# A change to a kernel

A Trainium2 kernel in raw Bass. Each change is traced through the code before it is run; then its result is given, and at the end why.

## The inputs

From the reference program:

~~~python
D_MODEL = 2048
BATCH = 1
SEQ = 256
DEPTH = 1
PLE_DIM = 256
MIX_WIDTH = D_MODEL
LRU_WIDTH = MIX_WIDTH // 2
LRU_BLOCKS = 16
LRU_BLOCK_DIM = LRU_WIDTH // LRU_BLOCKS
CONV_WIDTH = 4
LRU_C = 8.0
HEAD_DIM = 64
N_HEADS = (MIX_WIDTH - LRU_WIDTH) // HEAD_DIM
N_KV = 4
HEADS_PER_KV = N_HEADS // N_KV
KV_W = N_KV * HEAD_DIM
CMP_LEN = 32
CMP_STRIDE = 16
CMP_HIDDEN = 256
SEL_BLOCK = 64
N_SELECT = 16
N_LOCAL_FORCED = 2
WINDOW = 512
Q_BLOCK = 128
SEL_Q_CHUNK = 32
N_BUCKETS = 32
MAX_DISTANCE = 128
D_FF = 4 * D_MODEL
NORM_EPS = 1e-6
NEG_INF = -1e30
FORCE_SCORE = 1e4
IN_SIZES = (LRU_WIDTH, LRU_WIDTH, N_HEADS * HEAD_DIM, KV_W, KV_W, KV_W, KV_W, KV_W, KV_W, 3 * N_HEADS)
IN_DIM = sum(IN_SIZES)
SPLIT_POINTS = tuple(int(v) for v in np.cumsum(IN_SIZES)[:-1])
DEPTH_2 = 2
CTX_LEN = 256
GRID_W = 64
D_MIX = D_MODEL
ATT_WIDTH = D_MIX // 2
POOL_WIDTH = D_MIX // 4
CONV_WIDTH_2 = D_MIX - ATT_WIDTH - POOL_WIDTH
ATT_HEADS = 8
ATT_HD = ATT_WIDTH // (2 * ATT_HEADS)
def setup_inputs(seed=0):
    out = dict(first_inputs(seed))
    for name, value in second_inputs(seed + 1).items():
        if name != "x":
            out[name + "_2"] = value
    return out
def setup_inputs(seed=0):
    import zlib
    import numpy as np
    out = dict(_drawn_inputs(seed))
    spreads = {}
    factors = {'lru_ba': 8.0,
     'lru_bx': 8.0,
     'cmp_pe_k': 5.624,
     'b_mod_2': 5.995,
     'norm_g_2': 6.825,
     'lambda_q1_2': 8.0,
     'lambda_k1_2': 7.837,
     'lambda_q2_2': 64.0,
     'lambda_k2_2': 64.0,
     'subln_g_2': 22.844,
     'pool_scale_2': 8.0,
     'b_dw_2': 55.855,
     'conv_ln_g_2': 39.476,
     'conv_ln_b_2': 64.0}
    for name, (base, spread) in spreads.items():
        noise = np.random.default_rng([zlib.crc32(name.encode()), seed]).standard_normal(out[name].shape)
        drawn = base * np.exp(spread * noise) if base else spread * noise
        out[name] = jnp.asarray(drawn.astype(out[name].dtype))
    for name, factor in factors.items():
        out[name] = (out[name] * factor).astype(out[name].dtype)
    return out
~~~

## The kernel

This version passes the check below. Parts that the changes do not touch are left out, as marked.

~~~python
from contextlib import ExitStack
import numpy as np
import concourse.bass as bass
from concourse import mybir
F32 = mybir.dt.float32
F32R = mybir.dt.float32r
ALU = mybir.AluOpType
ACT = mybir.ActivationFunctionType
AX = mybir.AxisListType
P = 128
SEQ = 256
TB = SEQ // P
D = 2048
KT = D // P
CH = 512
UK = 4
UPC = KT // UK
# ... lines 18 to 20 left out
GATES = 48
# ... lines 22 to 29 left out
MODCH = 3 * D // CH
MODSS = 2 * D // CH
# ... lines 32 to 37 left out
MODB = [(0, MODSS + i) for i in range(MODCH - MODSS)] + [(1, i) for i in range(MODCH)]
VEC_TILES = 5
C_MIXPRE, C_MLPPRE, C_GLRU, C_GNSA, C_NG2, C_CONVW, C_CONVB, C_LAM = 0, 16, 32, 40, 48, 80, 112, 120
C_BA, C_BX, C_PSCALE, C_BDW, C_LNG, C_LNB, C_C, C_CCTX = 128, 136, 144, 152, 160, 168, 176, 192
C_BMOD, C_PEK, C_PEV = 256, 352, 368
C_DW = 384
# ... lines 44 to 49 stand in the diff
    n = 255 - np.arange(CH)
    pos = np.maximum(n, 0)
    large = 16 + (np.log(np.maximum(pos, 1).astype(np.float32) / np.float32(16)) / np.float32(np.log(8.0))
                  * np.float32(16)).astype(np.int32)
# ... lines 54 to 61 left out
    for half, p in enumerate((t // 64, t % 64)):
        ang = p.astype(np.float32)[:, None] * inv[None, :]
        cos[:, 32 * half:32 * half + 32] = np.concatenate([np.cos(ang)] * 2, 1)
        sin[:, 32 * half:32 * half + 32] = np.concatenate([-np.sin(ang), np.sin(ang)], 1)
    rcount = np.zeros((4, SEQ), np.float32)
    for g, w in enumerate((2, 4, 8, 16)):
# ... lines 68 to 73 left out
def build(nc, I, out):
    ctx = ExitStack()
    with ctx:
# ... lines 77 to 91 left out
        ones = sb("ones", [P, P])
# ... lines 93 to 97 left out
        stat = sb("stat", [P, 16])
# ... lines 99 to 111 left out
        with region(0) as st:
            h = sb("h", [P, TB, D], F32, st)
            raw = sb("raw", [P, UPC, UK, CH], F32, st)
            ax_hi = sb("ax_hi", [P, KT, SEQ], F32R, st)
            ax_lo = sb("ax_lo", [P, KT, SEQ], F32R, st)
# ... lines 117 to 138 left out
        with region(AY) as st:
# ... lines 140 to 147 left out
            with ExitStack() as st2_:
# ... lines 149 to 152 left out
                thT = sb("thT", [P, 8, SEQ], F32, st2_)
# ... lines 154 to 170 left out
        zgT = modp_a[0:GATES, 0:SEQ]
# ... lines 172 to 261 left out
        with region(182272) as st:
            modp_b = sb("modp_b", [P, CH], F32, st)[:, :]
# ... lines 264 to 289 left out
        ps = ctx.enter_context(nc.psum_tensor("ps", [P, 8, CH], F32))
# ... lines 291 to 320 left out
        BY = {ph.name: ph for ph in PH}
# ... lines 322 to 340 left out
        for sm in (1, 0):
            PREPS.append(dict(
                name=f"m2_1{sm}", src=(h, xa)[sm], kt=KT, rms=True, mat=eye, xn=xa,
                junk=(zst[:, 0].rearrange("p a b -> p (a b)"), W1.e[:, :, :, :].rearrange("p a b c -> p (a b c)"))[sm],
                hi=(ax_hi, ay_hi)[sm], lo=(ax_lo, ay_lo)[sm], off=0, tmp=tmp,
                scale=lambda k, sm=sm: modc[:, 1, sm, 1, k:k + 1], shift=lambda k, sm=sm: modc[:, 1, sm, 0, k:k + 1], units=0))
        t, nr, nt = 0, 0, 0
        for pr in PREPS:
            pr["t0"], pr["r0"], pr["n0"] = t, nr, nt
            t += pr["kt"] // 2
            nt += pr["kt"] // 2 if pr["tmp"] is not None else 0
# ... lines 352 to 355 left out
        def steps(name):
            return range(PR[name]["kt"] // 2)
        class Unit:
            def __init__(self, ph, i, u, r, s, p, a):
# ... lines 360 to 366 stand in the diff
                ph = BY[name]
                k = done.get(name, 0)
                done[name] = k + 1
                if ph.split and k % UPC == 0:
                    a_ += 2
                out_.append(Unit(ph, k // UPC, k % UPC, r_, s_ if ph.split else None, None if ph.split else p_, a_))
                s_, p_ = s_ + (1 if ph.split else 0), p_ + (0 if ph.split else 1)
            return out_
        order = []
        for n in range(37):
            order += ["in1" if n < 36 else "in1g"] + ["mod0"] * sum(at.count(n) for at in MOD0_AT)
# ... lines 378 to 384 stand in the diff
        HAND = laid(order)
        SPLIT = [x for x in HAND if x.s is not None]
        def of(name):
            return [x for x in HAND if x.ph.name == name]
        IN1, MOD0, CTX0, CMP, PP = of("in1") + of("in1g"), of("mod0"), of("in2_0c"), of("cmp"), of("pp")
        MOD1 = of("mod1")
        OUT1, MLP, GATE, X0 = of("out1"), of("mlp"), of("gate"), of("in2_0x")
# ... lines 392 to 395 left out
        ROWS = [m_ for m_, (l, col) in enumerate(MODB) if col >= MODSS]
        COLS = [m_ for m_, (l, col) in enumerate(MODB) if col < MODSS]
        def before(those, m_):
            return len([i for i in those if i < m_])
        def chunk(xs, i):
            return xs[UPC * i:UPC * i + UPC]
# ... lines 402 to 411 left out
        def half(x, b):
            return x.a + b, (x.a + b) % 3
# ... lines 414 to 426 left out
        raw_in = [sem(f"raw_in{i}") for i in range(UPC)]
        plain_used = sem("plain_used")
        hi_ready, lo_ready = sem("hi_ready"), sem("lo_ready")
        unit_used = sem("unit_used")
        half_done, half_out = sem("half_done"), sem("half_out")
# ... lines 432 to 438 left out
        const_in, ones_set = sem("const_in"), sem("ones_set")
# ... lines 440 to 453 left out
        def wcols(ph, i):
            if isinstance(i, int):
                return slice(ph.col0 + i * CH, ph.col0 + i * CH + ph.width)
            return bass.ds(i * CH + ph.col0, CH)
# ... lines 458 to 470 left out
        def ev(name):
            if name not in one_shot:
                one_shot[name] = sem(name)
            return one_shot[name]
# ... lines 475 to 515 left out
        def _(sp):
            sp.dma_start(eye[:, :], I["k_eye"]).then_inc(ev("x_in0"), 16)
            sp.dma_start(h[:, :, 0:CH], x_rows[:, :, 0:CH]).then_inc(ev("x_in0"), 16)
            for n, x in enumerate(HAND):
# ... lines 520 to 527 stand in the diff
                        sp.dma_start(dst, src).then_inc(const_in, 16)
                if n >= UPC:
                    prev = HAND[n - UPC]
                    if prev.s is not None:
# ... lines 532 to 538 stand in the diff
                elif x.ph.name == "in1g":
                    sp.dma_start(used(raw[:, x.slot], x).rearrange("p (k n) -> p k n", n=GATES), x.ph.w[:, :, wcols(x.ph, 0)])\
                      .then_inc(raw_in[x.slot], 16)
                elif x.ph.kind == "pp":
                    sp.dma_start(raw[:, x.slot, 0:2, :], I["ple_proj"][0].rearrange("(k p) n -> p k n", p=P)[
                        :, :, x.u * CH:x.u * CH + CH]).then_inc(raw_in[x.slot], 16)
                elif x.ph.kind == "modb":
                    l, col = MODB[x.i]
                    sp.dma_start(raw[:, x.slot], w_mod[l][:, UK * x.u:UK * x.u + UK, col * CH:col * CH + CH])\
                      .then_inc(raw_in[x.slot], 16)
                elif x.ph.name == "mlp":
# ... lines 550 to 554 left out
                    sp.dma_start(raw[:, x.slot], src).then_inc(raw_in[x.slot], 16)
                else:
                    sp.dma_start(raw[:, x.slot], x.ph.w[:, UK * x.k:UK * x.k + UK, wcols(x.ph, x.col)])\
                      .then_inc(raw_in[x.slot], 16)
            for n, (b, c_) in enumerate(((0, slice(0, CH)), (0, slice(CH, 3 * CH)), (0, slice(3 * CH, D)), (1, slice(3 * CH, D)))):
                sp.wait_ge(ev("fin_ready"), n + 1)
                sp.dma_start(out[0, b * P:b * P + P, c_], h[:, b, c_]).then_inc(ev("out_done"), 16)
            sp.wait_ge(ev("out_done"), 16 * 5)
        @block.tensor
        def _(pe):
            mm = nc.tensor.matmul
            def prep(name, groups=None):
                for g in groups or steps(name):
                    pr, g, n = group(name, g)
                    if pr["rms"] and g == 0 and "late" not in pr:
                        pe.wait_ge(xn_ready, 2 * pr["r0"] + 2)
                    if n >= 4:
                        pe.wait_ge(a_lo, n - 3)
                    for k in range(2):
                        for b in range(TB):
                            src = pr["xn"][:, b, (2 * g + k) * P:(2 * g + k) * P + P]
                            dst = ps[:, 4 + n % 4, (k * TB + b) * P:(k * TB + b + 1) * P]
                            if pr["mat"] is eye:
                                ins = nc.tensor.transpose(dst, src, eye[:, :])
                            else:
                                ins = mm(dst, src, flip[:, :], start=True, stop=True)
# ... lines 581 to 587 stand in the diff
                    if b == 0:
                        pe.wait_ge(lo_ready, 2 * x.s + kh + 1)
                    if x.u == 0 and a >= 3 and kh == 0:
                        pe.wait_ge(half_out, a - 2)
                    if i == 2 and middle is not None:
                        middle()
                    tt = slice(b * P, b * P + P)
                    dst = ps[:, bank, :]
                    for k in range(2 * kh, 2 * kh + 2):
                        kk, nth = UK * x.k + k, UK * x.u + k
                        mm(dst, hi_[:, kk, tt], whi[:, x.s % 2, k, :], start=(nth == 0), stop=False)
                        mm(dst, hi_[:, kk, tt], wlo[:, x.s % 2, k, :], start=False, stop=False)
                        ins = mm(dst, lo_[:, kk, tt], whi[:, x.s % 2, k, :], start=False, stop=(nth == KT - 1))
                    if x.u == UPC - 1 and (b, kh) == (0, 1):
                        ins.then_inc(half_done, 1)
                    if b == 1:
                        ins.then_inc(unit_used, 1)
            def gates_unit(x, A):
                pe.wait_ge(lo_ready, 2 * x.s + 2)
                pe.wait_ge(half_out, x.a - 1)
# ... lines 608 to 611 left out
                for k in range(KT):
                    c_ = slice(k * w, k * w + w)
# ... lines 614 to 617 left out
                ins.then_inc(unit_used, 2)
            def mod_products(y, bank):
                pe.wait_ge(raw_in[y.slot], y.landed)
                for k in range(UK):
                    ins = mm(ps[32 * k:32 * k + 32, bank, :], cvec[:, UK * y.u + k, :], raw[:, y.slot, k],
                             start=(y.u == 0), stop=(y.u == UPC - 1))
                ins.then_inc(plain_used, 1)
            def mod_columns(modp, bank):
                for j in range(4):
                    ins = mm(ps[:, bank, 2 * j:2 * j + 2], modp[:, j * P:j * P + P], sel[:, :], start=True, stop=True)
                ins.then_inc(ev("modc_sum"), 1)
            AX_, AY_ = (ax_hi, ax_lo), (ay_hi, ay_lo)
# ... lines 630 to 637 stand in the diff
                prep("mix1", range(4, 8))
                yield 1
                pe.wait_ge(const_in, 16 * N_VEC)
                pe.wait_ge(ev("vec_cols"), 1)
# ... lines 642 to 650 left out
            def lru():
                for src, chunks, slot in ((zu, 2, 9), (zg, 4, 17)):
                    yield slot
                    pe.wait_ge(ev("vec_cols"), 4)
                    pe.wait_ge(half_out, 2 * chunks)
# ... lines 656 to 674 left out
                pe.wait_ge(ones_set, 3)
                pe.wait_ge(ev("lru_sig"), 16)
                for j in range(8):
                    if j % 4 == 0:
                        pe.wait_ge(ev("lru_ysq"), j // 4 + 1)
                    ins = mm(ps[:, 4, 0:SEQ], ones[:, :], aT[:, j, :], start=(j == 0), stop=(j == 7))
# ... lines 681 to 683 left out
                prep("m2_01", range(0, 2))
                yield 35
                prep("m2_01", range(2, 4))
                yield 36
                prep("m2_01", range(4, 8))
            early, beside = Beside(vectors()), Beside(lru())
            for n, x in enumerate(IN1):
                if n < UPC:
                    pe.wait_ge(a_lo, PR["mix1"]["t0"] + 2 * (n + 1))
                done = [m_ for m_, at in enumerate(MOD0_AT) if n == at[3] + 1]
# ... lines 694 to 703 stand in the diff
                        if y.p == 0:
                            pe.wait_ge(ev("cvec_ready"), 1)
                        elif y.u == 0:
                            pe.wait_ge(ev("modc_set"), y.i)
                        mod_products(y, 3)
                beside(n)
            def nsa():
                yield 0
                pe.wait_ge(half_out, 20)
                pe.wait_ge(ev("modc_set"), MODSS)
                pe.wait_ge(a_lo, PR["m2_01"]["t0"] + 8)
                for b in range(TB):
                    ins = nc.tensor.transpose(ps[:, 7, b * GATES:b * GATES + GATES], zgT[:, b * P:b * P + P], eye[0:GATES, 0:GATES])
# ... lines 717 to 740 left out
                for x in CMP:
# ... lines 742 to 745 left out
                    pe.wait_ge(raw_in[x.slot], x.landed)
# ... lines 747 to 959 left out
            for n, x in enumerate(MLP):
                q, j = x.i // 8, x.i % 8
                if x.u == 2 and 1 <= j <= 4:
                    turn(x, j - 1)
                if x.i == 0:
                    pe.wait_ge(a_lo, PR["mlp"]["t0"] + 2 * (x.u + 1))
# ... lines 966 to 979 stand in the diff
                    else:
                        mm(ps[0:2, 3, :], sel[:, :], modp_b, start=True, stop=True).then_inc(ev("modc_sum"), 1)
                beside(n)
                if n == 120:
# ... lines 984 to 989 left out
            def heads(l, W, xs):
                at = {n: (l + (n in SHARED)) * k for n, k in TOTAL.items()}
                end = lambda p: chunk(xs, p)[0].a + 2
                for n in range(54):
                    yield n + 1
                    if n - 3 in S_AT:
# ... lines 996 to 999 left out
                        if j % 8 == 0:
                            pe.wait_ge(half_out, end((AT_V0, AT_V1)[j // 8]))
# ... lines 1002 to 1019 left out
            def mixing(l, W, xs):
                at = {n: (l + (n in SHARED)) * k for n, k in TOTAL.items()}
                end = lambda p: chunk(xs, p)[0].a + 2
                for n in range(54):
# ... lines 1024 to 1031 left out
                    if n == 12:
                        pe.wait_ge(half_out, end(AT_U))
# ... lines 1034 to 1050 left out
                    if n in TURNS:
# ... lines 1052 to 1057 left out
                        elif src == "c":
                            pe.wait_ge(half_out, chunk(CTX1, i // 2)[0].a + 2)
# ... lines 1060 to 1089 left out
                    if n in (46, 47):
                        pe.wait_ge(half_out, end((AT_GP, AT_GC)[n - 46]))
# ... lines 1092 to 1124 left out
            def small(i):
                y = PP[i]
                pe.wait_ge(raw_in[y.slot], y.landed)
# ... lines 1128 to 1134 left out
            mix0, mix1 = Beside(mixing(0, W0, X0)), Beside(mixing(1, W1, X1))
            heads0, heads1 = Beside(heads(0, W0, X0)), Beside(heads(1, W1, X1))
            for n, x in enumerate(REST):
# ... lines 1138 to 1147 left out
                if x in O0[0:UPC] + O1[0:UPC]:
                    pe.wait_ge(ev("yT_lo"), 7 * (x in O1) + (7 if x.u == UPC - 1 else 5))
# ... lines 1150 to 1163 left out
        def _(act):
# ... lines 1165 to 1176 left out
            def prep(name, groups=None):
                for g in groups or steps(name):
                    pr, g, n = group(name, g)
                    if pr["units"] and g == 0:
                        act.wait_ge(unit_used, 2 * pr["units"])
                    k = pr["off"] + 2 * g
                    if pr["tmp"] is None:
                        act.wait_ge(t_psum, n + 1)
                        src = ps[:, 4 + n % 4, :].rearrange("p (k t) -> p k t", k=2)
                        if pr["scale"] is None:
                            ins = A(pr["hi"][:, k:k + 2, :], src, ACT.Copy)
                        else:
                            for k_ in range(2):
                                ins = A(pr["hi"][:, k + k_, :], src[:, k_], ACT.Copy, scale=pr["scale"](2 * g + k_))
                        ins.then_inc(a_hi, 1)
                        continue
# ... lines 1193 to 1200 stand in the diff
            def root(n):
                act.wait_ge(ev("rms_sum"), n + 1)
                A(rinv[:, n, :], rinv[:, n, :], ACT.Sqrt, bias=epsc[:, 0:1], scale=1.0 / D).then_inc(ev("rms_root"), 1)
            def mod_part(m_, y, modp, bank):
                act.wait_ge(plain_used, y.p + 1)
                if m_:
                    act.wait_ge(ev("modc_sum"), m_)
                A(modp, ps[:, bank, :], ACT.Copy).then_inc(ev("modp_in"), 1)
            def mod_row(m_):
                k = before(ROWS, m_)
                act.wait_ge(ev("modc_sum"), MODSS + m_ + 1)
                if k >= 2:
                    act.wait_ge(mod_out[k % 2], 16 * (k // 2))
                A(modst_b[:, k % 2, :], ps[0:2, 3, :], ACT.Copy).then_inc(ev("mod_row"), 1)
            act.dma_start(vmix[:, :], rows(I["norm_mix_pre"][0])).then_inc(ev("x_in0"), 16)
# ... lines 1216 to 1221 stand in the diff
            prep("mix1", range(2, 4))
            hand_split(IN1[1])
            prep("mix1", range(4, 8))
            halves = [slice(0, 4), slice(4, 8)]
            def lru():
# ... lines 1227 to 1235 left out
                for hf in range(2):
                    yield 18 + 2 * hf
                    for i, (dst, b0, cb) in enumerate(((rT, 4, C_BA), (igT, 6, C_BX))):
# ... lines 1239 to 1251 left out
                for hf, hs in enumerate(halves):
                    yield 24 + hf
                    act.wait_ge(ev("lru_q"), hf + 1)
                    A(thT[:, hs, :], thT[:, hs, :], ACT.Sqrt).then_inc(ev("lru_sqrt"), 1)
                for hf, hs in enumerate(halves):
                    yield 27 + 2 * hf
                    act.wait_ge(ev("lru_y"), hf + 1)
                    A(aT[:, hs, :], xc[:, hs, :], ACT.Square).then_inc(ev("lru_ysq"), 1)
# ... lines 1260 to 1269 left out
            def early():
# ... lines 1271 to 1273 left out
                act.wait_ge(ones_set, 4)
# ... lines 1275 to 1277 left out
                act.wait_ge(ones_set, 5)
# ... lines 1279 to 1302 left out
            act.wait_ge(half_out, 18)
            def nsa():
                yield 0
                for b in range(TB):
                    for i, src in enumerate((0, 1, 2, 4)):
                        A(kdup[b][:, 4 * i:4 * i + 4, 0, :], k4(b, src), ACT.Copy).then_inc(ev("nsa_dup"), 1)
                yield 1
                act.wait_ge(unit_used, 2 * IN1[-1].s + 2)
                for hs in halves:
                    A(ax_hi[:, hs, :], thT[:, hs, :], ACT.Copy).then_inc(ev("lru_hi"), 1)
                yield 3
                act.wait_ge(ev("nsa_gr"), 2)
                A(gsig[:, :, :], ps[:, 7, 0:TB * GATES].rearrange("p (b n) -> p b n", b=TB), ACT.Sigmoid).then_inc(ev("nsa_gs"), 1)
# ... lines 1316 to 1320 left out
                for n in range(len(BATCH) + 3):
# ... lines 1322 to 1335 left out
                    if 2 <= n < len(BATCH) + 2:
# ... lines 1337 to 1342 left out
                        if att == 0:
                            A(PT[0:NCMP, 0:4, :].rearrange("p a b -> p (a b)"), ps[0:NCMP, 5, :], ACT.Copy).then_inc(ev("S_PT"), 1)
# ... lines 1345 to 1356 left out
            def squares(xs, i, n):
                for b in range(TB):
                    a, bank = half(chunk(xs, i)[0], b)
                    act.wait_ge(unit_used, 2 * chunk(xs, i)[3].s + 2) if b else act.wait_ge(half_done, a // 2 + 1)
# ... lines 1361 to 1378 left out
            def hT_part(c):
                act.wait_ge(hT_psum, c + 1)
                act.wait_ge(unit_used, 2 * MLP[32 * (c // 4)].s)
                A(ay_hi[:, UK * (c % 4):UK * (c % 4) + UK, :].rearrange("p (a b) c -> p a (b c)", b=2), ps[:, 4:6, :],
                  ACT.Copy).then_inc(hT_hi, 1)
            def down_squares(i):
                for b in range(TB):
                    act.wait_ge(half_out, chunk(MLP, 28 + i)[0].a + b + 1)
# ... lines 1387 to 1391 left out
            def context():
# ... lines 1393 to 1395 left out
                for n in range(5, 128):
# ... lines 1397 to 1414 left out
                    if n in C_TURNS:
                        m_ = C_TURNS.index(n)
                        act.wait_ge(ev("e_T"), 3 + m_)
                        A(cqk[:, m_ % 4 // 2, 2 * (m_ % 2):2 * (m_ % 2) + 2, :], pair(6), ACT.Copy).then_inc(ev("e_c"), 1)
# ... lines 1419 to 1427 left out
                    if n - 3 in S_CTX:
# ... lines 1429 to 1432 left out
                        A(caT[:, :], ps[:, 7, 0:SEQ], ACT.Copy).then_inc(ev("d_aTc"), 1)
# ... lines 1434 to 1466 left out
                    if n == 112:
                        act.wait_ge(ev("c_poolo"), 2)
                        A(ax_hi[:, 8:12, :], cgpr[:, :, :], ACT.Copy).then_inc(ev("e_hi"), 1)
                        act.wait_ge(ev("c_y"), 2)
                        A(ax_hi[:, 12:16, :], cgcT[:, :, :], ACT.Copy).then_inc(ev("e_hi"), 1)
                    if n in (113, 117):
                        act.wait_ge(ev("d_yT"), (n - 109) // 4)
                        for i in range(2):
                            hd = n - 113 + 2 * i
                            A(ax_hi[:, hd:hd + 2, :], pair(6 + i), ACT.Copy, scale=csub[:, 0:1]).then_inc(ev("e_hi"), 1)
            beside = Beside(context())
            for n, x in enumerate(MLP):
                if n >= 2:
                    hand_split(x)
# ... lines 1481 to 1490 stand in the diff
                for b in range(TB):
                    a, bank = half(chunk(GATE, i)[0], b)
                    act.wait_ge(unit_used, 2 * chunk(GATE, i)[3].s + 2) if b else act.wait_ge(half_done, a // 2 + 1)
                    if i >= 2:
                        act.wait_ge(gate_mul, 2 * (i - 2) + b + 1)
                    A(zst[:, i % 2, b], ps[:, bank, :], ACT.Sigmoid).then_inc(half_out, 1)
            def mixing(l, W, xs):
                at = {n: (l + (n in SHARED)) * k for n, k in TOTAL.items()}
                for n in range(54):
                    yield n
                    if n == 8:
                        act.wait_ge(half_out, chunk(CTX1, 3)[0].a + 2) if l else act.wait_ge(ev("kv_in"), 32)
                        A(W.vc[:, :, :], vcr[:, :, :], ACT.Copy).then_inc(ev("d_in"), 1)
# ... lines 1504 to 1515 left out
                    if n in TURNS:
# ... lines 1517 to 1523 left out
                        A(dst, pair(7), ACT.Copy).then_inc(ev("d_Tc"), 1)
# ... lines 1525 to 1540 left out
                    if n - 2 in S_AT:
# ... lines 1542 to 1545 left out
                        A(W.aT[:, j % 2, :], ps[:, 5, :], ACT.Copy).then_inc(ev("d_aTc"), 1)
# ... lines 1547 to 1572 left out
                    if n == 48:
                        act.wait_ge(ev("c_poolo"), at["c_poolo"] + 2)
                        A(W.hi[:, 8:12, :], gpr[:, :, :], ACT.Copy).then_inc(ev("y_hi"), 1)
                    if n in (49, 50):
                        i = n - 49
                        act.wait_ge(ev("c_y"), at["c_y"] + i + 1)
                        A(W.hi[:, 12 + 2 * i:14 + 2 * i, :], W.gcT[:, 2 * i:2 * i + 2, :], ACT.Copy).then_inc(ev("y_hi"), 1)
# ... lines 1580 to 1585 left out
            def rows_out(xs, i, dst, f=ACT.Copy):
                for b in range(TB):
                    a, bank = half(chunk(xs, i)[0], b)
                    if i == 0 and b == 0:
                        act.wait_ge(half_out, a)
                    act.wait_ge(unit_used, 2 * chunk(xs, i)[3].s + 2) if b else act.wait_ge(half_done, a // 2 + 1)
                    A(dst[:, b, :], ps[:, bank, :], f).then_inc(half_out, 1)
# ... lines 1593 to 1606 left out
            mix0, mix1 = Beside(mixing(0, W0, X0)), Beside(mixing(1, W1, X1))
# ... lines 1608 to 1656 left out
        def _(dve):
# ... lines 1658 to 1667 left out
            def prep(name, groups=None):
                for g in groups or steps(name):
                    pr, g, n = group(name, g)
                    if pr["tmp"] is None:
                        dve.wait_ge(a_hi, n + 1)
                        k = pr["off"] + 2 * g
                        src = ps[:, 4 + n % 4, :].rearrange("p (k t) -> p k t", k=2)
                        if pr["scale"] is None:
                            ins = V.tensor_tensor(pr["lo"][:, k:k + 2, :], src, f32v(pr["hi"][:, k:k + 2, :]), ALU.subtract)
                        else:
                            for k_ in range(2):
                                ins = V.scalar_tensor_tensor(out=pr["lo"][:, k + k_, :], in0=src[:, k_], scalar=pr["scale"](2 * g + k_),
                                                             in1=f32v(pr["hi"][:, k + k_, :]), op0=ALU.mult, op1=ALU.subtract)
                        ins.then_inc(a_lo, 1)
                        continue
                    dve.wait_ge(t_psum, n + 1)
                    if n >= 4:
                        dve.wait_ge(a_lo, n - 3)
                    for k in range(2):
                        kk = 2 * g + k
                        src = ps[:, 4 + n % 4, k * SEQ:k * SEQ + SEQ]
                        if pr["shift"] is None:
                            ins = V.tensor_scalar(pr["tmp"][:, n % 4, k], src, pr["scale"](kk), None, ALU.mult)
                        else:
                            ins = V.tensor_scalar(pr["tmp"][:, n % 4, k], src, pr["scale"](kk), pr["shift"](kk), ALU.mult, ALU.add)
                    ins.then_inc(t_tmp, 1)
# ... lines 1694 to 1716 left out
            halves = [slice(0, 4), slice(4, 8)]
            def lru():
                yield 5
                dve.wait_ge(a_lo, PR["mix1"]["t0"] + 8)
# ... lines 1721 to 1771 left out
                for hf, hs in enumerate(halves):
# ... lines 1773 to 1779 left out
                    V.tensor_tensor(xc[:, hs, :], rT[:, hs, :], gT[:, hs, :], ALU.mult).then_inc(ev("lru_y"), 1)
# ... lines 1781 to 1794 left out
            def keep(j):
                for b in range(TB):
                    a = 2 * j + b
                    dve.wait_ge(unit_used, 8 * j + 8) if b else dve.wait_ge(half_done, j + 1)
                    V.tensor_scalar(kept(j)[:, b], ps[:, a % 3, :], rinv[:, 5, b:b + 1], None, ALU.mult).then_inc(half_out, 1)
            def early():
                yield 1
                for b in range(TB):
                    dve.wait_ge(rms_ready, b + 1)
                    V.reciprocal(rinv[:, 5, b:b + 1], stat[:, 2 + b:3 + b]).then_inc(xn_ready, 1)
# ... lines 1805 to 1821 left out
            def mod_set(l, m_, count):
                bm = cols[:, C_BMOD + 48 * l:C_BMOD + 48 * l + 2 * KT]
                dve.wait_ge(ev("modc_sum"), count)
                k0 = 4 * (m_ % 4)
                for sm in range(2):
                    col = ps[:, 3, sm:8:2]
                    if m_ < 4:
                        ins = V.tensor_tensor(modc[:, l, sm, 0, k0:k0 + 4], col, bm[:, k0:k0 + 4], ALU.add)
                    else:
                        link(V.scalar_tensor_tensor(out=modc[:, l, sm, 1, k0:k0 + 4], in0=col, scalar=1.0,
                                                    in1=bm[:, KT + k0:KT + k0 + 4], op0=ALU.add, op1=ALU.add))
                        ins = V.tensor_tensor(modc[:, l, sm, 1, k0:k0 + 4], modc[:, l, sm, 1, k0:k0 + 4],
                                              cols[:, C_NG2 + KT * l + k0:C_NG2 + KT * l + k0 + 4], ALU.mult)
                ins.then_inc(ev("modc_set"), 1)
            def mod_columns():
                for m_ in range(MODSS):
                    yield MOD0_AT[m_][3] + 1
                    mod_set(0, m_, m_ + 1)
            steps_ = [Beside(early()), Beside(mod_columns()), Beside(lru())]
# ... lines 1841 to 1851 stand in the diff
                for b in range(TB):
                    ins = V.tensor_scalar(zgt[:, b, :], ps[:, 7, b * GATES:b * GATES + GATES], rinv[:, 5, b:b + 1], None, ALU.mult)
                ins.then_inc(ev("zgt_in"), 1)
                for b in range(TB):
                    for i, src in enumerate((0, 1, 2, 4)):
                        V.tensor_copy(kdup[b][:, 4 * i:4 * i + 4, 1, :], zkv[:, b, src].rearrange("p (g d) -> p g d", d=64))\
                            .then_inc(ev("nsa_dup2"), 1)
                dve.wait_ge(ev("nsa_qT"), 1)
                dve.wait_ge(a_lo, PR["m2_01"]["t0"] + 8)
# ... lines 1861 to 1876 stand in the diff
                            for e in range(2):
                                rows = slice(64 * e, 64 * e + 64)
                                kt_ = kT[rows, 4 * kv:4 * kv + 4, e:SEQ]
                                src = bass.AP(kt_.tensor, kt_.offset, [list(kt_.ap[0]), [2, 16], [SEQ, 4], [16, NCMP]])
# ... lines 1881 to 1936 left out
            def evacuated(xs, i, b):
                x = chunk(xs, i)
                dve.wait_ge(unit_used, 2 * x[3].s + 2) if b else dve.wait_ge(half_done, x[0].a // 2 + 1)
                return ps[:, half(x[0], b)[1], :]
            def to_memory(xs, i):
# ... lines 1942 to 1944 left out
                for b in range(TB):
                    stage_ = zsc[:, zi % 2, b] if xs is CTX0 else zst[:, zi % 2, b]
                    V.tensor_copy(stage_, evacuated(xs, i, b)).then_inc(half_out, 1)
# ... lines 1948 to 1953 left out
            def gained(i):
                if i == 0:
                    dve.wait_ge(ev("gb_in"), 16)
                for b in range(TB):
                    src = evacuated(OUT1, i, b)
                    dve.wait_ge(ev("post_sq"), 2 * i + b + 1)
                    V.tensor_tensor(yb[:, b, i * CH:i * CH + CH], src, gain[0][:, i * CH:i * CH + CH], ALU.mult).then_inc(half_out, 1)
# ... lines 1961 to 1985 left out
            def hT_part(c):
                dve.wait_ge(hT_hi, c + 1)
                V.tensor_tensor(ay_lo[:, UK * (c % 4):UK * (c % 4) + UK, :].rearrange("p (a b) c -> p a (b c)", b=2), ps[:, 4:6, :],
                                f32v(ay_hi[:, UK * (c % 4):UK * (c % 4) + UK, :]).rearrange("p (a b) c -> p a (b c)", b=2),
                                ALU.subtract).then_inc(hT_lo, 1)
            def evac_mlp(i):
                q, j = i // 8, i % 8
                for b in range(TB):
                    src = evacuated(MLP, i, b)
                    if j < 4:
# ... lines 1996 to 1998 left out
                        V.tensor_scalar(zst[:, c % 2, b], src, rinv[:, 1, b:b + 1], 0.0, ALU.mult, ALU.max).then_inc(half_out, 1)
                    else:
                        dst = yb[:, b, (j - 4) * CH:(j - 3) * CH]
                        if q == 0:
                            V.tensor_copy(dst, src).then_inc(half_out, 1)
                        else:
                            V.tensor_tensor(dst, src, dst, ALU.add).then_inc(half_out, 1)
# ... lines 2006 to 2013 left out
            def context():
                for n in range(128):
# ... lines 2016 to 2031 left out
                    if n - 2 in S_CTX:
# ... lines 2033 to 2038 left out
                        V.scalar_tensor_tensor(out=ce[:, 0, :], in0=ce[:, 1, :], scalar=cst[:, s_, 6:7],
                                               in1=ce[:, 0, :], op0=ALU.mult, op1=ALU.subtract).then_inc(ev("d_a"), 1)
# ... lines 2041 to 2046 left out
                    if n == 85:
# ... lines 2048 to 2051 left out
                        V.tensor_tensor(cbv[:, :, :], cbv[:, :, :], cln[:, 0, :].unsqueeze(1).broadcast_to([P, 4, SEQ]),
                                        ALU.subtract).then_inc(ev("e_mu"), 1)
# ... lines 2054 to 2075 left out
                    if n == 113:
                        for i, t_ in enumerate((cgpr, cgcT)):
                            dve.wait_ge(ev("e_hi"), i + 1)
                            V.tensor_tensor(ax_lo[:, 8 + 4 * i:12 + 4 * i, :], t_[:, :, :], f32v(ax_hi[:, 8 + 4 * i:12 + 4 * i, :]),
                                            ALU.subtract).then_inc(ev("e_lo"), 1)
                    if n in (114, 118):
                        for i in range(2):
                            hd = n - 114 + 2 * i
                            dve.wait_ge(ev("e_hi"), 3 + hd // 2)
                            V.scalar_tensor_tensor(out=ax_lo[:, hd:hd + 2, :], in0=ps[:, 6 + i, :].rearrange("p (g t) -> p g t", g=2),
                                                   scalar=csub[:, 0:1], in1=f32v(ax_hi[:, hd:hd + 2, :]),
                                                   op0=ALU.mult, op1=ALU.subtract).then_inc(ev("e_lo"), 1)
            early, beside = Beside(c_maxima()), Beside(context())
            for n, x in enumerate(MLP):
                early(n - 2)
                if n >= 2:
                    if n % 4 == 1:
# ... lines 2093 to 2100 stand in the diff
                if n % 4 == 3 and 1 <= x.i % 8 <= 4:
                    hT_part(x.i // 8 * 4 + x.i % 8 - 1)
            def gated(i):
                for b in range(TB):
                    dve.wait_ge(half_out, chunk(GATE, i)[0].a + b + 1)
                    if b == 0:
                        dve.wait_ge(plain_used, PP[i].p + 1)
                    c_ = slice(i * CH, i * CH + CH)
                    link(V.tensor_tensor(zst[:, i % 2, b], zst[:, i % 2, b], ps[:, 4 + 2 * (i % 2) + b, :], ALU.mult))
                    V.tensor_tensor(h[:, b, c_], h[:, b, c_], zst[:, i % 2, b], ALU.add).then_inc(gate_mul, 1)
            def scaled(i):
                c_ = slice(i * CH, i * CH + CH)
# ... lines 2113 to 2115 left out
            def ctx_residual(i):
# ... lines 2117 to 2120 left out
                dve.wait_ge(half_out, a)
                for b in range(TB):
                    V.tensor_tensor(ft[b], evacuated(F1, i, b), fgate[:, c_], ALU.mult).then_inc(half_out, 1)
                for b in range(TB):
                    dve.wait_ge(half_out, a + b + 1)
# ... lines 2126 to 2136 left out
            def mixing(l, W, xs):
                at = {n: (l + (n in SHARED)) * k for n, k in TOTAL.items()}
                end = lambda p: chunk(xs, p)[0].a + 2
                def gated_heads(i):
                    dve.wait_ge(half_out, end((AT_GA0, AT_GA1)[i]))
# ... lines 2142 to 2147 left out
                def heads_low(i):
                    for m_ in range(2):
                        dve.wait_ge(ev("y_hi"), at["y_hi"] + 4 + 2 * i + m_)
                        hd = 4 * i + 2 * m_
                        V.scalar_tensor_tensor(out=W.lo[:, hd:hd + 2, :],
                                               in0=ps[:, (5, 3)[i] + m_, :].rearrange("p (g t) -> p g t", g=2),
                                               scalar=subcol[:, 0:1], in1=f32v(W.hi[:, hd:hd + 2, :]),
                                               op0=ALU.mult, op1=ALU.subtract).then_inc(ev("yT_lo"), 1)
                for n in range(54):
                    yield n
                    if n - 1 in S_AT:
# ... lines 2159 to 2164 left out
                        V.scalar_tensor_tensor(out=W.e[:, j % 2, 0, :], in0=W.e[:, j % 2, 1, :], scalar=stx[:, s_, 6:7],
                                               in1=W.e[:, j % 2, 0, :], op0=ALU.mult, op1=ALU.subtract).then_inc(ev("d_a"), 1)
# ... lines 2167 to 2187 left out
                    if n == 42:
                        dve.wait_ge(ev("c_s1"), at["c_s1"] + 1)
                        link(V.tensor_scalar(W.ln[:, 0, :], ps[:, 7, 0:SEQ], 1.0 / 512, None, ALU.mult))
                        V.tensor_tensor(bvx[:, :, :], bvx[:, :, :], W.ln[:, 0, :].unsqueeze(1).broadcast_to([P, 4, SEQ]),
                                        ALU.subtract).then_inc(ev("c_mu"), 1)
# ... lines 2193 to 2200 left out
                    if n == 48:
# ... lines 2202 to 2206 left out
                        V.tensor_tensor(W.lo[:, 8:12, :], gpr[:, :, :], f32v(W.hi[:, 8:12, :]), ALU.subtract).then_inc(ev("yT_lo"), 1)
# ... lines 2208 to 2214 left out
                    if n in (49, 50):
                        i = n - 49
                        dve.wait_ge(ev("y_hi"), at["y_hi"] + 2 + i)
                        V.tensor_tensor(W.lo[:, 12 + 2 * i:14 + 2 * i, :], W.gcT[:, 2 * i:2 * i + 2, :],
                                        f32v(W.hi[:, 12 + 2 * i:14 + 2 * i, :]), ALU.subtract).then_inc(ev("yT_lo"), 1)
# ... lines 2220 to 2243 left out
            early1, mix1 = Beside(maxima(1, W1)), Beside(mixing(1, W1, X1))
# ... lines 2245 to 2298 left out
        def _(pool):
# ... lines 2300 to 2302 left out
            def prep(name, groups=None):
                for g in groups or steps(name):
                    pr, g, n = group(name, g)
                    k = pr["off"] + 2 * g
                    pool.wait_ge(a_hi, n + 1)
                    nc.gpsimd.tensor_tensor(pr["lo"][:, k:k + 2, :], pr["tmp"][:, n % 4], f32v(pr["hi"][:, k:k + 2, :]),
                                            ALU.subtract).then_inc(a_lo, 1)
# ... lines 2310 to 2330 left out
            def store_ctx(chunks):
                for i in chunks:
                    zi = i
                    pool.wait_ge(half_out, chunk(CTX0, i)[0].a + 2)
# ... lines 2335 to 2348 left out
            pool.wait_ge(a_lo, PR["mlp"]["t0"] + 8)
# ... lines 2350 to 2361 left out
            def window_sums():
# ... lines 2363 to 2374 left out
                TT(cd[:, :, :], cd[:, :, :], cup[:, :, 8:8 + SEQ], ALU.subtract).then_inc(ev("c_pool"), 1)
# ... lines 2376 to 2409 left out
            def ctx_loads(i):
                cs = slice(2 * CH * i, 2 * CH * i + 2 * CH)
# ... lines 2412 to 2416 left out
            def ctx_store(i):
                pool.wait_ge(ev("f_done"), i + 1)
                c_ = slice((i % 2) * CH, (i % 2) * CH + CH)
                dma(c1_d.rearrange("(b p) n -> p b n", p=P)[:, :, i * CH:i * CH + CH], fctx[:, :, c_]).then_inc(ev("f_out"), 16)
            for i in range(8 * FF_Q):
                if i == 1:
                    pool.wait_ge(ev("e_T"), 1)
# ... lines 2424 to 2430 stand in the diff
                        dma(mod_d[l][:, col * CH:col * CH + CH], modst_b[:, k % 2, :]).then_inc(mod_out[k % 2], 16)
                if i % 8 < 4:
                    c = i // 8 * 4 + i % 8
                    for b in range(TB):
                        pool.wait_ge(half_out, chunk(MLP, i)[0].a + b + 1)
# ... lines 2436 to 2438 left out
            for zp in range(2):
                pool.wait_ge(mod_out[zp], 16 * len(ROWS) // 2)
# ... lines 2441 to 2457 left out
            def mixing(l, W, xs):
# ... lines 2459 to 2461 left out
                pool.wait_ge(unit_used, 2 * (F1, CTX1)[l][-1].s + 2)
# ... lines 2463 to 2465 left out
                pool.wait_ge(half_out, end(AT_B))
# ... lines 2467 to 2479 left out
                TT(W.d[:, :, :], W.d[:, :, :], up[:, :, 8:8 + SEQ], ALU.subtract).then_inc(ev("c_pool"), 1)
# ... lines 2481 to 2486 left out
                for p in (AT_Q0, AT_K0, AT_Q1, AT_K1):
                    x4 = W.rows[p][:, :, :].rearrange("p b (h f) -> p b h f", h=8)
                    x6 = W.rows[p][:, :, :].rearrange("p b (h r a f) -> p b h r a f", h=8, r=2, a=2)
                    pool.wait_ge(half_out, end(p))
# ... lines 2491 to 2548 left out
~~~

## The check

Each version is built for the chip and then run in the instruction-level simulator with its race detector on. The run must end, and the outputs must be finite and agree with the reference within bounds. A version can fail by a data race, a semaphore race, a deadlock, NaN or inf, wrong values, a read of memory that it has not written, or a refusal by the build. The simulator fills memory that was never written with NaN and refuses most reads of bytes that still belong to an earlier tile.

## Change 1, to the kernel above

~~~diff
--- before.py
+++ after.py
@@ -44,6 +44,7 @@
 LAM_INIT = [0.8 - 0.6 * float(np.exp(-0.3 * l)) for l in range(2)]
 BATCH = [(att, g, tb) for g in range(4) for att in range(3) for tb in range(TB)]
 N_VEC, N_CONST = 1 + 18 + 2, 4 + 4
+MOD1_AT = 4
 MOD0_AT = [(3 + 4 * m, 4 + 4 * m, 5 + 4 * m, 5 + 4 * m) for m in range(8)]
 def host_constants():
     eye = np.eye(P, dtype=np.float32)
@@ -360,7 +361,7 @@
                 self.ph, self.i, self.u, self.r, self.s, self.p, self.a = ph, i, u, r, s, p, a
                 self.k = KORD[u] if ph.name in ("out2_0", "out2_1") else u
                 self.col = ORD[i] if ph.name in ("in2_0x", "in2_1x") else i
-                self.slot, self.landed = r % UPC, 16 * (r // UPC + 1)
+                self.slot, self.landed = r % UPC, 16 * (r // UPC + (2 if r % UPC == 0 else 1))
         def laid(order):
             out_, done, s_, p_, a_ = [], {}, 0, 0, -2
             for r_, name in enumerate(order):
@@ -378,7 +379,7 @@
         order += ["in2_0c"] * 5 + ["cmp", "in2_0c", "in2_0c"] * 4 + ["in2_0c"] * 35
         order += ["out1"] * 16 + ["in2_0c"] * 4
         for n in range(128):
-            order += ["mlp"] + (["mod1"] * 2 if n < 7 * len(MODB) and n % 7 in (1, 4) else [])
+            order += ["mlp"] + (["mod1"] * 2 if MOD1_AT <= n < 7 * len(MODB) + MOD1_AT and (n - MOD1_AT) % 7 in (1, 4) else [])
         order += ["out2_0c"] * 8 + ["gate", "gate", "pp", "gate", "gate"] * 4 + ["out2_0c"] * 8
         for l in range(2):
             order += (["in2_1c"] * 16 if l else []) + [f"in2_{l}x"] * 52 + [f"out2_{l}"] * 16
@@ -520,8 +521,9 @@
                 if n == 1:
                     sp.wait_ge(ev("x_in0"), 48)
                     sp.dma_start(h[:, :, CH:2 * CH], x_rows[:, :, CH:2 * CH]).then_inc(ev("x_in1"), 16)
+                    sp.wait_ge(raw_in[0], 16)
+                if n == 2:
                     sp.dma_start(h[:, :, 2 * CH:D], x_rows[:, :, 2 * CH:D]).then_inc(ev("x_in2"), 16)
-                    sp.wait_ge(raw_in[0], 16)
                 if n == UPC:
                     sp.wait_ge(ones_set, 2)
                     for dst, src in small[8:]:
@@ -532,7 +534,11 @@
                         sp.wait_ge(lo_ready, 2 * prev.s + 2)
                     else:
                         sp.wait_ge(plain_used, prev.p + 1)
-                if x.ph.kind == "cmp":
+                if n == 0:
+                    for kh in range(2):
+                        ks = slice(2 * kh, 2 * kh + 2)
+                        sp.dma_start(raw[:, 0, ks], x.ph.w[:, ks, wcols(x.ph, x.col)]).then_inc(raw_in[0], 16)
+                elif x.ph.kind == "cmp":
                     src = I["cmp_w1_k" if x.u < 2 else "cmp_w1_v"][0].rearrange("(k p) n -> p k n", p=P)
                     sp.dma_start(raw[:, x.slot].rearrange("p a b -> p (a b)").rearrange("p (k n) -> p k n", n=256),
                                  src[:, 8 * (x.u % 2):8 * (x.u % 2) + 8, :]).then_inc(raw_in[x.slot], 16)
@@ -581,7 +587,7 @@
                     ins.then_inc(t_psum, 1)
             def hand_unit(x, A, middle=None):
                 hi_, lo_ = A
-                by_rows = x.u in (0, UPC - 1)
+                by_rows = x.u in (0, UPC - 1) and x.s > 0
                 for i in range(2 * TB):
                     b, kh = (i // 2, i % 2) if by_rows else (i % 2, i // 2)
                     a, bank = half(x, b)
@@ -630,8 +636,6 @@
             pe.wait_ge(ev("x_in0"), 48)
             nc.tensor.transpose(ps[:, 3, 0:KT], vmix[:, :], eye[0:KT, 0:KT]).then_inc(ev("vec_T"), 1)
             prep("mix1", range(0, 2))
-            pe.wait_ge(ev("x_in1"), 16)
-            prep("mix1", range(2, 4))
             def vectors():
                 yield 0
                 pe.wait_ge(ev("x_in2"), 16)
@@ -694,10 +698,13 @@
                 def total():
                     pe.wait_ge(ev("modp_in"), done[0] + 1)
                     mod_columns(modp_a, 3)
+                def second():
+                    pe.wait_ge(ev("x_in1"), 16)
+                    prep("mix1", range(2, 4))
                 if x.ph.name == "in1g":
                     gates_unit(x, AX_)
                 else:
-                    hand_unit(x, AX_, total if done else None)
+                    hand_unit(x, AX_, total if done else second if n == 0 else None)
                 early(n)
                 for m_, at in enumerate(MOD0_AT):
                     for y in MOD0[4 * m_ + at.index(n):4 * m_ + at.index(n) + at.count(n)] if n in at else []:
@@ -966,14 +973,14 @@
                 if j == 4:
                     pe.wait_ge(hT_lo, q * 4 + x.u + 1)
                 hand_unit(x, AX_ if j < 4 else AY_)
-                m_, at = n // 7, n % 7
-                if m_ < len(MODB) and at in (1, 4):
+                m_, at = (n - MOD1_AT) // 7, (n - MOD1_AT) % 7
+                if 0 <= m_ < len(MODB) and at in (1, 4):
                     if at == 1 and m_:
                         pe.wait_ge(ev("modc_set"), MODSS + before(COLS, m_))
                         pe.wait_ge(ev("mod_row"), before(ROWS, m_))
                     for u in ((0, 1) if at == 1 else (2, 3)):
                         mod_products(MOD1[4 * m_ + u], 3)
-                elif m_ < len(MODB) and at == 5:
+                elif 0 <= m_ < len(MODB) and at == 5:
                     pe.wait_ge(ev("modp_in"), MODSS + m_ + 1)
                     if m_ in COLS:
                         mod_columns(modp_b, 3)
@@ -1193,8 +1200,11 @@
                     act.wait_ge(t_tmp, n - pr["t0"] + pr["n0"] + 1)
                     A(pr["hi"][:, k:k + 2, :], pr["tmp"][:, n % 4], ACT.Copy).then_inc(a_hi, 1)
             def hand_split(x):
-                act.wait_ge(raw_in[x.slot], x.landed)
                 for kh in range(2):
+                    if x.s == 0:
+                        act.wait_ge(raw_in[0], 16 * kh + 16)
+                    elif kh == 0:
+                        act.wait_ge(raw_in[x.slot], x.landed)
                     if x.s >= 2:
                         act.wait_ge(unit_used, 2 * (x.s - 2) + kh + 1)
                     A(part(whi[:, x.s % 2], x, kh), part(raw[:, x.slot], x, kh), ACT.Copy).then_inc(hi_ready, 1)
@@ -1216,6 +1226,8 @@
             act.wait_ge(ones_set, 2)
             for dst, src in small[0:8]:
                 act.dma_start(dst, src).then_inc(const_in, 16)
+            act.wait_ge(ones_set, 3)
+            A(stat[:, 15:16], ones[:, 0:1], ACT.Copy)
             act.wait_ge(ev("vec_cols"), 1)
             prep("mix1", range(0, 2))
             hand_split(IN1[0])
@@ -1481,10 +1493,11 @@
                 beside(n - 2)
                 if n % 4 == 3 and 1 <= x.i % 8 <= 4:
                     hT_part(x.i // 8 * 4 + x.i % 8 - 1)
-                if n % 7 == 6 and n // 7 < len(MODB):
-                    mod_part(MODSS + n // 7, MOD1[4 * (n // 7) + 3], modp_b, 3)
-                if n % 7 == 1 and n // 7 - 1 in ROWS:
-                    mod_row(n // 7 - 1)
+                m_, at = (n - MOD1_AT) // 7, (n - MOD1_AT) % 7
+                if at == 6 and 0 <= m_ < len(MODB):
+                    mod_part(MODSS + m_, MOD1[4 * m_ + 3], modp_b, 3)
+                if at == 1 and m_ - 1 in ROWS:
+                    mod_row(m_ - 1)
                 if n % 4 == 2 and x.i > 28:
                     down_squares(x.i - 29)
             def sigmoids(i):
@@ -1841,11 +1854,12 @@
             for n, x in enumerate((IN1 + CTX0[0:2])[2:]):
                 if n >= 3 and n % 4 == 3:
                     keep(n // 4)
+                if x is CTX0[1]:
+                    dve.wait_ge(unit_used, 2 * IN1[-1].s + 2)
+                    V.tensor_copy(zgT, ps[0:GATES, half(IN1[-1], 0)[1], 0:SEQ]).then_inc(half_out, TB)
                 hand_low(x)
                 for beside in steps_:
                     beside(n)
-            dve.wait_ge(unit_used, 2 * IN1[-1].s + 2)
-            V.tensor_copy(zgT, ps[0:GATES, half(IN1[-1], 0)[1], 0:SEQ]).then_inc(half_out, TB)
             def nsa():
                 yield 0
                 dve.wait_ge(ev("nsa_gr"), 1)
@@ -1861,16 +1875,14 @@
                 V.tensor_copy(qT[:, :, :].rearrange("p (a b) t -> p a (b t)", b=2), ps[:, 3:7, :]).then_inc(ev("nsa_qc"), 1)
                 for half_ in range(2):
                     yield 1 + half_
-                    if half_ == 1:
-                        for i, hs in enumerate(halves):
-                            dve.wait_ge(ev("lru_hi"), i + 1)
-                            ins = V.tensor_tensor(ax_lo[:, hs, :], thT[:, hs, :], f32v(ax_hi[:, hs, :]), ALU.subtract)
-                        link(ins)
                     dve.wait_ge(ev("nsa_kT"), half_ + 1)
                     if half_ == 0:
                         dve.wait_ge(t_psum, PR["m2_01"]["t0"] + 8)
                     V.tensor_copy(kT[:, 8 * half_:8 * half_ + 8, :].rearrange("p (a b) t -> p a (b t)", b=2),
                                   ps[:, 3:7, :]).then_inc(ev("nsa_kc"), 1)
+                    hs = halves[half_]
+                    dve.wait_ge(ev("lru_hi"), half_ + 1)
+                    link(V.tensor_tensor(ax_lo[:, hs, :], thT[:, hs, :], f32v(ax_hi[:, hs, :]), ALU.subtract))
                     if half_ == 0:
                         dve.wait_ge(ev("nsa_kc"), 1)
                         for kv in range(2):
@@ -2093,8 +2105,9 @@
                         evac_mlp(n // 4 - 1)
                     hand_low(x)
                 beside(n - 2)
-                if n % 7 == 1 and n // 7 - 1 in COLS:
-                    mod_set(1, MODB[n // 7 - 1][1], MODSS + n // 7)
+                m_, at = (n - MOD1_AT) // 7, (n - MOD1_AT) % 7
+                if at == 1 and m_ - 1 in COLS:
+                    mod_set(1, MODB[m_ - 1][1], MODSS + m_)
                 if n == 122:
                     dve.wait_ge(ev("pT_psum"), 1)
                     V.tensor_copy(pT, ps[:, 3, :].rearrange("p (k t) -> p k t", k=2)).then_inc(ev("pT_ready"), 1)
@@ -2424,7 +2437,7 @@
                     dma(crcn[:, :, :].rearrange("p g t -> p (g t)"), everywhere(I["k_rcount"].rearrange("g t -> (g t)"), 4 * SEQ))\
                         .then_inc(ev("e_in"), 16)
                 for m_ in ROWS:
-                    if i == (7 * m_ + 8) // 4 + 1:
+                    if i == (7 * m_ + MOD1_AT + 8) // 4 + 1:
                         l, col = MODB[m_]
                         k = before(ROWS, m_)
                         pool.wait_ge(ev("mod_row"), k + 1)
~~~

### Trace

1. The diff, in order.
   - `MOD1_AT = 4`: a new constant that shifts the mod1 units inside the MLP.
   - `landed`: for slot 0 it becomes `16 * (r // UPC + 2)`.
   - `order`: mod1 positions move by 4.
   - SP: the x_in2 load moves from n == 1 to n == 2, and the `raw_in[0]` wait of 16 stays at n == 1.
   - SP, n == 0: the weight load of slot 0 becomes two DMAs, each +16 on `raw_in[0]`.
   - PE `hand_unit`: unit s == 0 goes by halves of K. `prep("mix1", range(2, 4))` moves into its middle.
   - PE, ACT, DVE and Pool: mod1 steps are recounted from `MOD1_AT`.
   - ACT `hand_split`: for s == 0 it waits 16, then 32, on `raw_in[0]`.
   - ACT: a one-column copy of `ones` into `stat[:, 15:16]`.
   - DVE: the zgT copy moves before `hand_low(CTX0[1])`; `ax_lo` halves are subtracted one per `half_`.

2. Counts of `raw_in[0]`. UPC = KT // UK = 4. Slot 0 is used by r = 0, 4, 8 and so on. After r = 0 the sum is 32; `landed` for r = 0 is 16 * 2 = 32. For r = 4 one more DMA makes 48, and `landed` is 16 * 3 = 48. For r = 8 both give 64. Slots 1 to 3 keep 16 * (r // 4 + 1). The totals agree, so no wait is unreachable.

3. MOD1 positions. MODCH = 12 and MODSS = 8, so MODB has 4 + 12 = 16 entries. The order places two units at n = 5 and 8, then 12 and 15, and last (m_ = 15) at n = 110 and 113. PE uses the same `(n - 4) % 7` in (1, 4), so 16 * 4 = 64 units match. At n < 4, floor division gives m_ = -1, and the guard `0 <= m_` closes it on PE. On ACT and DVE `m_ - 1` is then -2, in neither ROWS nor COLS. ACT takes the part at n = 4 + 7m + 6, and the row or DVE columns follow at 4 + 7(m + 1) + 1. For m = 15 that is n = 117, before the pT copy at n = 122. The last `n - 4` is 123, with m_ = 17, which does nothing.

4. Pool for ROWS: i = (7m + 12) // 4 + 1. For m = 0 it is 4; for m = 15 it is 117 // 4 + 1 = 30, below the 32 chunks if 8 * FF_Q is 32, as 128 MLP units imply. ACT writes that row at n = 7m + 12, around chunk (7m + 12) // 4. Each m still gets its trip.

5. PE unit 0. `by_rows` is false, so (b, kh) runs (0,0), (1,0), (0,1), (1,1). `lo_ready` is awaited at b == 0 for both kh: 1, then 2. Both banks get nth = 0 with start first. `unit_used` rises at b == 1: 1 after kh 0, 2 after kh 1, which is what `unit_used >= 2 * (x.s - 2) + kh + 1` asks later. At i == 2 `second` waits `x_in1` and transposes groups 2 and 3 into banks 6 and 7. Could ACT block it? ACT's order is prep(0, 2), hand_split(IN1[0]), prep(2, 4). Its split of unit 0 needs only raw data, so no cycle forms. IN1[1] waits `a_lo` for four groups, after `second` has run.

6. SP order. x_in1 is issued at n == 1, then `raw_in[0]` at 16 is awaited, then IN1[1]. x_in2 goes out at n == 2 with no new dependency. `vectors` on PE waits for it later. No hang.

7. The waits on `raw_in[0]` at unit 0. SP issues

   `for kh in range(2): ... sp.dma_start(raw[:, 0, ks], ...).then_inc(raw_in[0], 16)`

   with no wait between the two. ACT then does `act.wait_ge(raw_in[0], 16 * kh + 16)` and copies `part(raw[:, x.slot], x, kh)`. Can 16 be reached without the first DMA having landed? The Trainium skill, DMA page, states that the 16 is made of single increments by up to 16 engines that finish independently, and that completion is not FIFO per issuing engine. With two DMAs in flight on one semaphore, some engines of the second can fill the count while others of the first are outstanding: for example 12 from kh 0 and 4 from kh 1.

8. Does any line keep the second DMA back until the first has completed? Within n == 0 the loop holds only the two starts. SP's own wait for 16 comes at n == 1, after both. ACT waits for nothing else on SP's queue that would follow the first load: `ones_set`, `vec_cols` and `t_psum` concern other data. The same page says queue placement does not replace a wait. So the wait for 16 can be met by different increments, and nothing closes it. SP's wait at n == 1 has the same ambiguity, harmless for data there.

9. The passing code's habit, as contrast: shared semaphores such as `x_in0` are awaited at the full 48, `raw_in` is split by slot, and `mod_out` is indexed by `k % 2`. In the version before, one DMA of slot 0 was in flight at a time, because SP waits for the previous user's `lo_ready` or `plain_used`. The new split load, with its partial wait, breaks that.

10. DVE zgT move. IN1 has 37 units; the sliced list has 37 entries, and CTX0[1] is index 36. `keep(8)` runs at index 35, so `half_out` is 18 before zgT adds 2. The awaited `unit_used` needs `lo_ready` of IN1[-1], done at index 34. CTX0[0] was also lowered at 35, so PE is not held. Closed.

11. `ax_lo` halves. ACT raises `lru_hi` per half after `unit_used` of IN1[-1], so no in1 product still reads `ax`. DVE waits `lru_hi` 1, then 2, each before its subtraction, and each is linked. Readers of the later half lie in left-out lines, but it is written no later relative to `nsa_kc` 2 than one copy. ACT's copies need nothing from DVE's kT step in the printed lines.

12. `stat[:, 15:16]`: ACT waits `ones_set` 3. Who else uses column 15 lies in left-out lines. The operands are legal SBUF ones.

13. Weighing: everything else traced closes. The wait for 16 on `raw_in[0]` with two DMAs in flight is met very early and on every schedule is ambiguous by construction. The data read of the first half is unordered as a consequence, but the fault sits in the semaphore, so a semaphore race should be reported first.

Verdict before the run: it fails with a semaphore race (chance of passing: 10 in 100).

### Result

The version failed with a semaphore race.

~~~text
SemaphoreRace: SP (I-59) waits for semaphore $100 raw_in0 >= 16, which can be met by SP (I-54) (incremented it to 16) and also by SP (I-55) (incremented it to 32): on hardware the wait may pass after either.
~~~

## Trying a fix

Steps 7 and 8 found it: I-54 and I-55 are the kh 0 and kh 1 loads of slot 0, and SP's wait I-59 is the one at n == 1. The second half needs another counter; no semaphore is free, so `raw_in[3]` serves, with its reuse ordered.

~~~diff
--- before.py
+++ after.py
@@ -362,5 +362,5 @@
                 self.k = KORD[u] if ph.name in ("out2_0", "out2_1") else u
                 self.col = ORD[i] if ph.name in ("in2_0x", "in2_1x") else i
-                self.slot, self.landed = r % UPC, 16 * (r // UPC + (2 if r % UPC == 0 else 1))
+                self.slot, self.landed = r % UPC, 16 * (r // UPC + (2 if r % UPC == 3 else 1))
         def laid(order):
             out_, done, s_, p_, a_ = [], {}, 0, 0, -2
@@ -525,4 +525,6 @@
                 if n == 2:
                     sp.dma_start(h[:, :, 2 * CH:D], x_rows[:, :, 2 * CH:D]).then_inc(ev("x_in2"), 16)
+                if n == 3:
+                    sp.wait_ge(raw_in[3], 16)
                 if n == UPC:
                     sp.wait_ge(ones_set, 2)
@@ -538,5 +540,5 @@
                     for kh in range(2):
                         ks = slice(2 * kh, 2 * kh + 2)
-                        sp.dma_start(raw[:, 0, ks], x.ph.w[:, ks, wcols(x.ph, x.col)]).then_inc(raw_in[0], 16)
+                        sp.dma_start(raw[:, 0, ks], x.ph.w[:, ks, wcols(x.ph, x.col)]).then_inc(raw_in[3 * kh], 16)
                 elif x.ph.kind == "cmp":
                     src = I["cmp_w1_k" if x.u < 2 else "cmp_w1_v"][0].rearrange("(k p) n -> p k n", p=P)
@@ -1203,5 +1205,5 @@
                 for kh in range(2):
                     if x.s == 0:
-                        act.wait_ge(raw_in[0], 16 * kh + 16)
+                        act.wait_ge(raw_in[3 * kh], 16)
                     elif kh == 0:
                         act.wait_ge(raw_in[x.slot], x.landed)
~~~

The two halves count on `raw_in[0]` and `raw_in[3]`, each to 16. SP awaits `raw_in[3]` at 16 before the load of r = 3 raises it to 32, so that increment follows the one ACT counts. `landed` is 32 for r = 3 and 48 for r = 7. No semaphore is added. A left-out wait that bypasses `landed`, or DVE's left-out order around `second`, remains a risk. Chance of passing: 84 in 100.

The patched version passed the check.

The run confirms the separate counters and the counts that go with them; the patched version was not run on a chip. The patch cures the fault and keeps both halves in flight together. It gives up one freedom: the load of r = 3 now waits for the second half of unit 0. "no semaphore is free" cannot be read from the printed lines. The remark on DVE's order rests on left-out ones.

## Why change 1 failed

The message reports a wait that either of two increments can meet. It is a race because the second load's increment is ordered neither after the wait nor after the first load's increment. In the passing kernel SP's wait stood behind a single DMA, so 16 had one meaning.

A chip could be harmed (not run): by the Trainium skill's DMA page two DMAs in flight on one semaphore can fill the count early, so ACT could split bytes that had not landed. SP's wait alone guards no data.

The trace in hindsight. Both forecasts, of a semaphore race and then of a likely pass, were right. Steps 7 and 8 decided the case. The message names SP's wait rather than ACT's; step 8 had already noted that SP's "has the same ambiguity". The diff contradicts one phrase of step 6, "with no new dependency": the `x_in2` load was issued before `sp.wait_ge(raw_in[0], 16)` and now follows it. That wait needs only weight loads already issued, so the step's "No hang" stands. The recount agrees with `landed` 32, 48 and 64 on slot 0 in the failing version, 16 entries in MODB, mod1 units from n = 5 to 113, and 18 on `half_out` before zgT. Steps 11 and 12 rested partly on left-out lines, and step 4 took 32 chunks by inference. Step 11 is loosely put: the diff moves the subtraction of the second `ax_lo` half from before the copy that raises `nsa_kc` to 2 to after it, so a reader that relied on that count would lose its order; the run of the patched version reported none. The patched version keeps the mod1, zgT, `ax_lo` and `stat` edits, so the checker accepts them together; this settles nothing for a chip.

To carry over. When one load is split into several DMAs, check every wait below the full total on their shared semaphore, including an old wait on any queue, the issuing one too: unless an earlier DMA is awaited before the next is issued, a partial count does not say which one landed.
